# A change to a kernel

A Trainium2 kernel in Tile. Each change is traced through the code before it is run; then its result is given, and at the end why.

## The reference

~~~python
import numpy as np
def setup_inputs():
    batch, seq_len, vocab = 8, 1024, 8192
    logits = np.random.randn(batch, seq_len, vocab).astype(np.float32)
    labels = np.random.randint(0, vocab, (batch, seq_len)).astype(np.int32)
    return {
        "logits": logits,
        "labels": labels,
    }
def reference(logits: np.ndarray, labels: np.ndarray) -> np.ndarray:
    logits_max = np.max(logits, axis=-1, keepdims=True)
    exp_logits = np.exp(logits - logits_max)
    softmax = exp_logits / np.sum(exp_logits, axis=-1, keepdims=True)
    batch, seq_len, vocab = logits.shape
    one_hot = np.zeros_like(logits)
    batch_idx = np.arange(batch)[:, None]
    seq_idx = np.arange(seq_len)[None, :]
    one_hot[batch_idx, seq_idx, labels] = 1.0
    return (softmax - one_hot).astype(np.float32)
import numpy as _np_drawn
_drawn = setup_inputs
def setup_inputs():
    _np_drawn.random.seed(115843249)
    return _drawn()
~~~

## The kernel

This version passes the check below.

~~~python
from contextlib import ExitStack
import concourse.bass as bass
import concourse.tile as tile
from concourse import mybir
from concourse._compat import with_exitstack
P = 128
G = 2
SLOTS = 3
R = SLOTS * G
LAST = 4
@with_exitstack
def kernel_body(
    ctx: ExitStack,
    tc: tile.TileContext,
    logits: bass.AP,
    labels: bass.AP,
    out: bass.AP,
):
    nc = tc.nc
    fp32 = mybir.dt.float32
    i32 = mybir.dt.int32
    i16 = mybir.dt.int16
    Act = mybir.ActivationFunctionType
    Alu = mybir.AluOpType
    x_nv = logits.flatten_outer_dims()
    o_nv = out.flatten_outer_dims()
    N, V = x_nv.shape
    T = N // P
    B = T // G
    lab_bp = labels.rearrange("a b -> (a b)").rearrange("(b q) -> b q", q=G * P)
    x_b = x_nv.rearrange("(b p j) v -> b p j v", p=P, j=G)
    o_b = o_nv.rearrange("(b p j) v -> b p j v", p=P, j=G)
    const = ctx.enter_context(tc.tile_pool(name="const", bufs=1))
    psum = ctx.enter_context(tc.tile_pool(name="psum", bufs=1, space=bass.MemoryType.PSUM))
    X = const.tile([P, SLOTS, G, V], fp32)
    lab_raw = const.tile([B, G * P], labels.dtype)
    lab_f = const.tile([B, G, P], fp32)
    ident = const.tile([B, B], fp32)
    lab = const.tile([P, G, B], fp32)
    m, s, r = (const.tile([P, T], fp32, name=n) for n in ("m", "s", "r"))
    iota = psum.tile([P, V], i16)
    lab_ps = iota[:].bitcast(fp32)[:, :T].rearrange("p (j b) -> p j b", j=G)
    with tc.tile_critical():
        sem = tc.alloc_semaphore
        got = [[sem(f"got{i}{q}") for q in range(2)] for i in range(SLOTS)]
        put = [[sem(f"put{i}{q}") for q in range(2)] for i in range(SLOTS)]
        lab_got, dve, pe, pool = (sem(n) for n in ("lab_got", "dve", "pe", "pool"))
        count = {}
        def run(engine, waits, counter, method, **operands):
            for w in waits[:-1]:
                engine.wait_ge(*w)
            instruction = getattr(engine, method)(**operands)
            for w in waits[-1:]:
                instruction._wait_ge(*w)
            step = 16 if method == "dma_start" else 1
            instruction.then_inc(counter, step)
            count[counter.name] = count.get(counter.name, 0) + step
            return counter, count[counter.name]
        w_raw = run(nc.scalar, [], lab_got, "dma_start", out=lab_raw[:], in_=lab_bp)
        w = run(nc.gpsimd, [], pool, "memset", ap=ident[:], constant=0.0)
        w_ident = run(
            nc.gpsimd, [w], pool, "affine_select",
            out=ident[:], in_=ident[:], compare_op=Alu.not_equal, fill=1.0,
            base=0, pattern=[[-1, B]], channel_multiplier=1,
        )
        made = X[:, SLOTS - 1, G - 1, :].bitcast(i16)[:, :V]
        w_made = run(
            nc.gpsimd, [], pool, "iota", out=made, pattern=[[1, V]], base=0, channel_multiplier=0
        )
        step = mybir.dt.size(labels.dtype) // 4
        lab32 = lab_raw[:].bitcast(i32).rearrange("b (p j s) -> b j p s", j=G, s=step)
        w_lab = run(nc.vector, [w_raw], dve, "tensor_copy", out=lab_f[:], in_=lab32[:, :, :, 0])
        for j in range(G):
            w = run(
                nc.tensor, [w_ident, w_lab], pe, "transpose",
                out=lab_ps[:, j, :], in_=lab_f[:, j, :], identity=ident[:],
            )
        w_turned = run(nc.vector, [w], dve, "tensor_copy", out=lab[:], in_=lab_ps)
        w_iota = run(
            nc.vector, [w_turned, w_made], dve, "tensor_scalar",
            out=iota[:].bitcast(i32), in0=made.bitcast(i32), scalar1=0, scalar2=None, op0=Alu.bitwise_or,
        )
        def per_parity(name):
            return [sem(f"{name}{j}") for j in range(G)]
        max_of, exp_of, inv_of, scl_of, sub_of = map(per_parity, ("max", "exp", "inv", "scl", "sub"))
        def slot(k):
            return X[:, k // G, k % G, :]
        def column(a, k):
            return a[:, k : k + 1]
        def load(t):
            b, j = divmod(t, G)
            k = t % R
            after = [(put[k // G][q], t // R * 16) for q in range(G)] if t >= R else []
            after = after[j : j + 1] or [w_iota] * (t == R - 1)
            run(nc.sync, after, got[k // G][j], "dma_start", out=slot(k), in_=x_b[b, :, j, :])
        def row_max(k, n):
            run(
                nc.vector, [(got[k // G][k % G], n)], max_of[k % G], "tensor_reduce",
                out=column(m, k), in_=slot(k), axis=mybir.AxisListType.X, op=Alu.max, negate=True,
            )
        def row_exp(k, n):
            run(
                nc.scalar, [(max_of[k % G], n)], exp_of[k % G], "activation", out=slot(k),
                in_=slot(k), func=Act.Exp, bias=column(m, k), scale=1.0, accum_out=column(s, k),
            )
        def invert(k, n):
            run(
                nc.vector, [(exp_of[k % G], n)], inv_of[k % G], "reciprocal",
                out=column(r, k), in_=column(s, k),
            )
        def row_scale(k, n, c=slice(0, V)):
            run(
                nc.scalar, [(inv_of[k % G], n)], scl_of[k % G], "activation", out=slot(k)[:, c],
                in_=slot(k)[:, c], func=Act.Copy, bias=0.0, scale=column(r, k),
            )
        def subtract(k, n, label, c=slice(0, V)):
            run(
                nc.vector, [(scl_of[k % G], n)], sub_of[k % G], "scalar_tensor_tensor",
                out=slot(k)[:, c], in0=iota[:, c], scalar=label, in1=slot(k)[:, c],
                op0=Alu.is_equal, op1=Alu.subtract, reverse1=True,
            )
        def store(k, n, target, c=slice(0, V)):
            run(
                nc.scalar, [(sub_of[k % G], n)], put[k // G][k % G], "dma_start",
                out=target[:, c], in_=slot(k)[:, c],
            )
        def counter(engine, first):
            reg = engine.alloc_register(f"from{first}")
            engine.reg_mov(reg, first)
            return reg
        ROUNDS = T // R
        for t in range(T):
            load(t)
        row_max(0, 16)
        row_exp(0, 1)
        done = [counter(nc.vector, q + 1) for q in range(SLOTS)]
        landed = counter(nc.vector, 16)
        with nc.vector.Fori(0, ROUNDS * SLOTS, SLOTS) as b:
            for k in range(R):
                invert(k, done[k // G])
                if k == R - 1:
                    nc.vector.reg_add(landed, landed, 16)
                row_max((k + 1) % R, landed)
                subtract(k, done[k // G], lab[:, k % G, bass.ds(b + k // G, 1)])
            for reg in done:
                nc.vector.reg_add(reg, reg, SLOTS)
        done = [counter(nc.scalar, q + 1) for q in range(SLOTS)]
        with nc.scalar.Fori(0, ROUNDS * SLOTS, SLOTS) as b:
            for k in range(R):
                row_scale(k, done[k // G])
                if k == R - 1:
                    for reg in done[: SLOTS - 1]:
                        nc.scalar.reg_add(reg, reg, SLOTS)
                row_exp((k + 1) % R, done[(k + 1) % R // G])
                target = o_b[bass.ds(b + k // G, 1), :, k % G, :]
                store(k, done[k // G], target.rearrange("o p v -> (o p) v"))
            nc.scalar.reg_add(done[-1], done[-1], SLOTS)
        for t in range(ROUNDS * R, T - 1):
            k, n = t % R, t // G + 1
            invert(k, n)
            row_max(k + 1, 16 * (ROUNDS + 1))
            row_scale(k, n)
            row_exp(k + 1, n + k % G)
            subtract(k, n, lab[:, t % G, t // G : t // G + 1])
            store(k, n, o_b[t // G, :, t % G, :])
        k, n = (T - 1) % R, B
        invert(k, n)
        for q in range(4):
            c = slice(q * V // 4, (q + 1) * V // 4)
            row_scale(k, n, c)
            subtract(k, n + q, lab[:, G - 1, B - 1 : B], c)
        half = V // 2
        store(k, n + 1, o_b[B - 1, :, G - 1, :], slice(0, half))
        store(k, n + 3, o_b[B - 1, :, G - 1, :], slice(half, V))
        stored = {}
        for t in range(T):
            stored[t % R] = stored.get(t % R, 0) + 16
        stored[k] += 16
        for q in sorted(range(R), key=lambda q: (q - k - 1) % R):
            nc.scalar.wait_ge(put[q // G][q % G], stored[q])
_INS = ['logits', 'labels']
_OUTS = [((8, 1024, 8192), 'float32')]
def kernel(**inputs):
    import numpy as _np
    import concourse.bacc as _bacc
    import concourse.tile as _tile
    from concourse import mybir as _mybir
    from concourse.bass_utils import run_bass_kernel_spmd as _run
    nc = _bacc.Bacc("TRN2", target_bir_lowering=False, num_devices=1)
    arrays, args = {}, []
    for name in _INS:
        a = _np.ascontiguousarray(inputs[name])
        if a.dtype.kind in "iu":
            a = a.astype(_np.int64)
        arrays[f"in_{name}_dram"] = a
        args.append(nc.dram_tensor(f"in_{name}_dram", a.shape, _mybir.dt.from_np(a.dtype), kind="ExternalInput").ap())
    for i, (shape, dtype) in enumerate(_OUTS):
        dt = _mybir.dt.from_np(_np.dtype(dtype))
        args.append(nc.dram_tensor(f"out_{i}_dram", shape, dt, kind="ExternalOutput").ap())
    with _tile.TileContext(nc) as tc:
        kernel_body(tc, *args)
    r = _run(nc, [arrays], core_ids=[0])
    got = tuple(r.results[0][f"out_{i}_dram"] for i in range(len(_OUTS)))
    return got[0]
~~~

## The check

Each version is built for the chip and then run in the instruction-level simulator with its race detector on. The run must end, and the outputs must be finite and agree with the reference within bounds. A version can fail by a data race, a semaphore race, a deadlock, NaN or inf, wrong values, a read of memory that it has not written, or a refusal by the build. The simulator fills memory that was never written with NaN and refuses most reads of bytes that still belong to an earlier tile. Tile gives a tile its slot at its first write; tiles of one tag take their slots in the order in which the code first writes them, while other ready work may be reordered; a deadlock over slots is found when the kernel is built.

## Change 1, to the kernel above

~~~diff
--- before.py
+++ after.py
@@ -176,8 +176,10 @@
         for t in range(T):
             stored[t % R] = stored.get(t % R, 0) + 16
         stored[k] += 16
-        for q in sorted(range(R), key=lambda q: (q - k - 1) % R):
-            nc.scalar.wait_ge(put[q // G][q % G], stored[q])
+    full = nc.gpsimd.alloc_register("full")
+    for q in sorted(range(R), key=lambda q: (q - k - 1) % R):
+        nc.gpsimd.reg_mov(full, stored[q])
+        nc.gpsimd.wait_ge(put[q // G][q % G], full)
 _INS = ['logits', 'labels']
 _OUTS = [((8, 1024, 8192), 'float32')]
 def kernel(**inputs):
~~~

### Trace

1. The diff has one hunk.
 - It deletes the two lines ending the critical section, `for q in sorted(...)` and `nc.scalar.wait_ge(put[q // G][q % G], stored[q])`.
 - It adds, one indent level out (after `with tc.tile_critical():`), a Pool register `full`, and per q a `reg_mov(full, stored[q])` and a `wait_ge(put..., full)` on Pool.
 - Semaphores touched: the six `put`. No buffer, bank, tag or shape changes.

2. Values. N = 8192, T = 64, B = 32, R = 6, ROUNDS = 10. `stored` counts 16 per t: slots 0 to 3 occur 11 times (176), slots 4 and 5 occur 10 times (160). The last k is 63 % 6 = 3, so `stored[3]` becomes 192. The sort by (q - 4) % 6 gives 4, 5, 0, 1, 2, 3, so `full` takes 160, 160, 176, 176, 176, 192.

3. Are these totals reached? The Scalar loop stores each slot 10 times: 160. The tail, t = 60, 61, 62, stores slots 0, 1, 2 once more: 176. For slot 3 the two half stores add 32 to 160: 192. Each total is exactly everything ever posted to its semaphore, so no partial count can meet it; the Trainium skill's DMA page says only the full count means that all data landed.

4. Names. `put`, `stored`, `k` are function-level Python names, `G` and `R` module-level ones; a `with` block opens no scope. `run` is not used for the new lines, so `count` is unaffected. The sort's lambda parameter q shadows nothing harmful.

5. Is a register operand legal in a wait? The loops already do it: `invert(k, done[k // G])` passes a register into `_wait_ge`, while `row_scale` does so on Scalar. Here the register is allocated by `nc.gpsimd` and read by `nc.gpsimd`, the same engine.

6. Can the register go stale when rewritten? The wait takes the register itself, as `landed` does after `nc.vector.reg_add(landed, landed, 16)`. With program order kept, Pool executes mov 160, wait, mov 160, wait, mov 176 and so on; each wait blocks the following mov. If a mov of 192 slid ahead of the wait on slot 4, that wait could never end, since slot 4 stops at 160. The register read and write are on one sequencer, and code order is the order given by priority; no printed line supplies a reason to swap them.

7. Could the Pool waits be placed before the critical section? Pool's work inside is the memset, the `affine_select` and the `iota`. Were a wait for 160 ahead of them, `w_ident` would never be met, the transposes would stop, `w_iota` would never fire, and the run would hang. The critical section is earlier in code and one scheduling unit, with no input dependency to hold it back. The later waits have lower priority, so ordinary order puts them behind. Still, they carry no memory operand tying them to the unit; how registers and semaphores are tracked there is not printed.

8. What did the removed waits protect? They made Scalar stay until all stores landed. After removal Scalar ends at its last `dma_start`. X is not reused: the pools close with the function and nothing else is allocated. Completion of the output now rests on Pool reaching 192 on slot 3 before the kernel tail's drain and barrier, which include all engines.

9. Slot reuse inside is separate: `after = [(put[k // G][q], t // R * 16) ...]` on Sync remains. For t = 6 it waits for 16, for t = 63 for 160 on slot 3, before the last halves are issued. Those waits do not depend on the removed ones.

10. Semaphore race: is a `put` cleared or incremented past the Pool wait? The new values are final totals, and no printed line clears a `put`. Whether leaving the critical section retires semaphores allocated through `tc.alloc_semaphore` is not shown; the allocator belongs to the context `tc`, which lives on.

11. Neighbours on Pool: the instruction before is the `iota`, which finishes early; afterwards Pool idles in waits. No DMA is issued from Pool, so no descriptor work is delayed.

12. Weighing: counts, names and coverage all close. The riskiest new access is the `wait_ge` outside the critical section, closed by its code position after the unit and by totals 160, 176 and 192 equal to what the stores post. The remaining danger is a hang through reordering. The forecast is a pass, with limited confidence.

Verdict before the run: it passes the check (chance of passing: 62 in 100).

### Result

The version deadlocked.

~~~text
DeadlockException: Deadlock detected!
simulate(): machine quiescent with 8 timeline(s) still parked — deadlock:
  Core 0: DVE waits for PE, PE waits for PL, PL waits for ACT, ACT waits for DVE.
  The program has branches, so an instruction said to be still to come may never run.
  Core 0: DVE is stuck at I-83 (TensorCopy, kernel.py:52): pe (Sem114) is 0 and must be >= 2. PE I-80 (Matmult, kernel.py:52) would add 1, but comes 1 instruction after I-79, where PE is stuck; 1 more instruction would add to it.
  Core 0: PE is stuck at I-79 (EventSemaphore, just before kernel.py:52): pool (Sem115) is 0 and must be >= 2. PL I-73 (Memset, kernel.py:52) would add 1, but comes 7 instructions after I-247, where PL is stuck; 2 more instructions would add to it.
  Core 0: PL is stuck at I-247 (RegisterMove): put20 (Sem110) is 0 and must be >= 160. ACT I-207 (DMACopy, kernel.py:52) would add 16, but comes 27 instructions after I-151, where ACT is stuck.
  Core 0: ACT is stuck at I-151 (Activation, kernel.py:52): max0 (Sem116) is 0 and must be >= 1. DVE I-150 (TensorReduce, kernel.py:52) would add 1, but comes 3 instructions after I-83, where DVE is stuck; 4 more instructions would add to it.
  Core 0: SP is stuck at I-91 (DMACopy, kernel.py:52): dve (Sem113) is 1 and must be >= 3. DVE I-83 (TensorCopy, kernel.py:52) would add 1, but DVE is stuck at it; 1 more instruction would add to it.
~~~

## Trying a fix

Step 7 found this fault: Pool (PL) waits at I-247 for slot 4's `put20`, 0 of 160, 7 instructions before its memset I-73. Dedenting set this off, so `pool` stays 0 of 2. Indenting the added lines restores program order.

~~~diff
--- before.py
+++ after.py
@@ -177,8 +177,8 @@
             stored[t % R] = stored.get(t % R, 0) + 16
         stored[k] += 16
-    full = nc.gpsimd.alloc_register("full")
-    for q in sorted(range(R), key=lambda q: (q - k - 1) % R):
-        nc.gpsimd.reg_mov(full, stored[q])
-        nc.gpsimd.wait_ge(put[q // G][q % G], full)
+        full = nc.gpsimd.alloc_register("full")
+        for q in sorted(range(R), key=lambda q: (q - k - 1) % R):
+            nc.gpsimd.reg_mov(full, stored[q])
+            nc.gpsimd.wait_ge(put[q // G][q % G], full)
 _INS = ['logits', 'labels']
 _OUTS = [((8, 1024, 8192), 'float32')]
~~~

Inside the critical section Pool runs the memset, `affine_select` and `iota` before its first final wait, so the transposes can start. The totals 160, 160, 176, 176, 176 and 192 equal what the stores post. The remaining risk is `full`: a wait carried by the following `reg_mov` must read the old value, or 176 would be asked of slot 5, which ends at 160. Program order makes that unlikely, so a pass is expected. Chance of passing: 88 in 100.

The patched version passed the check.

The run confirms that the waits, placed inside the section, no longer block Pool's setup and that the totals held in `full` are reached; the patched version was not run on a chip. It cures the fault: Pool now does its setup before waiting. The Pool register and waits of the change stay, and only their place after the section is given up. No other printed place needs mending. The single hunk was tested alone.

## Why change 1 failed

Code order alone does not hold instructions outside the critical section behind it; the message shows the order built, and the code shows no tile tying the waits to the section. Before the change they stood inside it, behind the stores on Scalar. A chip would hang too: the skill pages give each engine its own instruction stream and call GpSimdE's queue strict FIFO, and this stream has the wait before the memset.

The trace in hindsight. Step 7 described this very cycle and then closed it with "The later waits have lower priority, so ordinary order puts them behind." Priority only ranks ready work; it is no dependency. The same step had noted that the waits "carry no memory operand tying them to the unit", and should have followed that to the failure.

Step 6 likewise leaned on "code order is the order given by priority"; the swap it feared is not what the message reports. Step 12 then rested the pass on "its code position after the unit".

Step 11's "the instruction before is the `iota`" is false for the built program, where the Memset comes after the waits. The counts 160, 176 and 192 in steps 2 and 3 are right, and the patched version passes with them unchanged.

To carry over. When a hand-written semaphore wait is moved out of a critical section, look for an explicit dependency that holds it behind the section; text order alone does not, and if the engine also has work inside the section that the awaited increments need, the kernel can deadlock.
